# A change to a kernel

A Trainium2 kernel in Tile. Each change is traced through the code before it is run; then its result is given, and at the end why.

## The inputs

From the reference program:

~~~python
D_MODEL = 2048
BATCH = 1
SEQ = 512
DEPTH = 1
CONV_WIDTH = D_MODEL // 2
CONV_KERNEL = 31
SSM_WIDTH = D_MODEL // 2
SSM_GROUP = 16
SSM_GROUPS = SSM_WIDTH // SSM_GROUP
SSM_STATE = 64
N_BRANCHES = 2
IN_WIDTH = 2 * CONV_WIDTH + SSM_WIDTH + N_BRANCHES * D_MODEL
PEER_HEADS = 8
PEER_KEYS = 128
PEER_EXPERTS = PEER_KEYS * PEER_KEYS
PEER_QDIM = 256
PEER_HALF = PEER_QDIM // 2
PEER_TOPK = 16
PEER_TOKEN_BLOCK = 128
RMS_EPS = 1e-6
LN_EPS = 1e-5
DT_MIN = 1e-3
DT_MAX = 1e-1
kernel_name = "hybrid_conv_s5_peer_block"
~~~

The reference program's inputs, by name, type and shape:

~~~text
x: float32 [1, 512, 2048]
norm_mix: float32 [1, 2048]
w_in: float32 [1, 2048, 7168]
b_gate: float32 [1, 4096]
conv_w_dw: float32 [1, 31, 1024]
conv_b_dw: float32 [1, 1024]
conv_ln_g: float32 [1, 1024]
conv_ln_b: float32 [1, 1024]
conv_w_out: float32 [1, 1024, 2048]
ssm_a_re: float32 [1, 64, 64]
ssm_a_im: float32 [1, 64, 64]
ssm_log_dt: float32 [1, 64]
ssm_b_re: float32 [1, 64, 64, 16]
ssm_b_im: float32 [1, 64, 64, 16]
ssm_c_re: float32 [1, 64, 16, 64]
ssm_c_im: float32 [1, 64, 16, 64]
ssm_d: float32 [1, 1024]
ssm_w_val: float32 [1, 1024, 2048]
ssm_w_gate: float32 [1, 1024, 2048]
w_out: float32 [1, 2048, 2048]
norm_ffn: float32 [1, 2048]
peer_w_q: float32 [1, 2048, 2048]
peer_sub_keys: float32 [1, 8, 2, 128, 128]
peer_u: float32 [1, 16384, 2048]
peer_v: float32 [1, 16384, 2048]
norm_final: float32 [2048]
~~~

## The kernel

This version passes the check below. Parts that the changes do not touch are left out, as marked.

~~~python
from contextlib import ExitStack, nullcontext
import concourse.bass as bass
import concourse.tile as tile
from concourse import mybir
from concourse._compat import with_exitstack
F32 = mybir.dt.float32
F32R = mybir.dt.float32r
I32 = mybir.dt.int32
U32 = mybir.dt.uint32
AF = mybir.ActivationFunctionType
ALU = mybir.AluOpType
AX = mybir.AxisListType
T = 512
D = 2048
KD = D // 128
NM = 8
HK = 128
TB = 4
NX = 32
NY = 36
V_G1, V_BG, V_CB, V_LG, V_LB, V_DS, V_G2, V_GF, V_TAP = 0, 16, 48, 56, 64, 72, 104, 120, 136
V_END = V_TAP + 8 * 31
C_ID, C_MQ, C_MN, C_MH, C_IO, C_END = 0, 128, 130, 132, 134, 262
GA = 128
GB = 32
REP = 128 // GB
G0 = GA + GB
ND = T - G0
BLKS = [(0, 128), (128, 128), (256, 96)]
NE = 128
LEAD = 24
TAPS = 10
P1 = 2.8
P2 = 4.0
LAG = 6
GM = 1
TAIL = 2
NR = 18
NROW = 2
RLEAD = 1.0
GRP = 4
def _mul(nc, o, a, b):
    nc.vector.tensor_tensor(o, a, b, op=ALU.mult)
def _sub(nc, o, a, b):
    nc.vector.tensor_tensor(o, a, b, op=ALU.subtract)
def _add(nc, o, a, b):
    nc.vector.tensor_tensor(o, a, b, op=ALU.add)
def _ts(nc, o, a, s1, s2, op0, op1):
    nc.vector.tensor_scalar(o, a, s1, s2, op0=op0, op1=op1)
MAGIC = 12582912.0
def _round(nc, o, a, mulby):
    _ts(nc, o, a, mulby, MAGIC, ALU.mult, ALU.add)
    _ts(nc, o, o, MAGIC, None, ALU.subtract, ALU.bypass)
def _horner(nc, o, z, cs):
    _ts(nc, o, z, cs[0], cs[1], ALU.mult, ALU.add)
    for c in cs[2:]:
        _mul(nc, o, o, z)
        _ts(nc, o, o, c, None, ALU.add, ALU.bypass)
def _exp(nc, o, x, t, ti):
    k, r, p, w = t
    _ts(nc, x, x, -110.0, 89.0, ALU.max, ALU.min)
    _round(nc, k, x, 1.44269504088896341)
    nc.vector.scalar_tensor_tensor(r, k, -0.693359375, x, op0=ALU.mult, op1=ALU.add)
# ... lines 64 to 75 left out
    for e in (r, w):
        _ts(nc, e, e, 127.0, None, ALU.add, ALU.bypass)
        nc.vector.tensor_copy(ti, e)
        nc.vector.tensor_scalar(ti, ti, 23, None, op0=ALU.logical_shift_left)
        _mul(nc, p if e is r else o, p, ti.bitcast(F32))
    yield 5
def _sincos(nc, s, c, x, t):
# ... lines 83 to 112 left out
def _pair_rows(nc, i, j, p, t, u):
    _ts(nc, t, p, 8.0, 3.5, ALU.max, ALU.subtract)
    _ts(nc, t, t, 0.125, -1.0, ALU.mult, ALU.add)
    _ts(nc, t, t, MAGIC, MAGIC, ALU.add, ALU.subtract)
    nc.vector.scalar_tensor_tensor(i, p, 64.0, t, op0=ALU.subtract, op1=ALU.max)
    _ts(nc, t, i, 1.0, 8.0, ALU.min, ALU.mult)
    nc.vector.scalar_tensor_tensor(u, i, 8.0, t, op0=ALU.mult, op1=ALU.add)
    _sub(nc, u, p, u)
    _ts(nc, j, u, 0.0, None, ALU.max, ALU.bypass)
@with_exitstack
def kernel_body(ctx, tc, xT, vecs, cst, w_in, conv_w_out, w_vg, w_out, w_q, keysT,
                      sprm, sb_ch, sb_st, sc_st, gffn, gfin, peer_u, peer_ut, peer_v, peer_vt, out):
    nc = tc.nc
    MS = bass.MemoryType
    const = ctx.enter_context(tc.tile_pool(name="const", bufs=1))
    dram = ctx.enter_context(tc.tile_pool(name="dram", bufs=1, space=MS.DRAM))
    wp = ctx.enter_context(tc.tile_pool(name="wp", bufs=2))
    vec = const.tile([128, V_END], F32, name="vec")
    cs = const.tile([128, C_END], F32, name="cs")
    ones = const.tile([128, 128], F32, name="ones")
# ... lines 133 to 135 left out
    d_gate = dram.tile([32, 128, T], F32, name="d_gate")
    d_u = dram.tile([1024, 4, 128], F32, name="d_u")
    d_z = dram.tile([1024, 4, 128], F32, name="d_z")
    d_lb = dram.tile([4, 2, 1024, 64], F32, name="d_lb")
    d_x2 = dram.tile([KD, 128, T], F32, name="d_x2")
    d_p = dram.tile([4, 64, 64], F32, name="d_p")
    d_k = dram.tile([32, 32, 128], F32, name="d_k")
    d_g = dram.tile([ND // 32, NE // GRP, 128, GRP, 32], F32, name="d_g")
    d_eb = dram.tile([GB, 128], I32, name="d_eb")
    d_gb = dram.tile([GB, 128], F32, name="d_gb")
    d_ga = [dram.tile([128, ND], F32, name=f"d_ga{j}") for j in range(LEAD)]
    yst = ExitStack()
    yp = yst.enter_context(tc.tile_pool(name="yp", bufs=NY, side="right"))
    tp = yst.enter_context(tc.tile_pool(name="tp", bufs=2, side="right"))
    xst = ExitStack()
    xp = xst.enter_context(tc.tile_pool(name="xp", bufs=NX))
    pst = ExitStack()
    pp = pst.enter_context(tc.tile_pool(name="pp", bufs=1, space=MS.PSUM))
    def blk(name, dt=F32, pool=None):
        return (pool or yp).tile([128, T], dt, name=name, tag="blk")
    def blks(name, n, dt=F32, pool=None):
        return [blk(f"{name}{i}", dt, pool) for i in range(n)]
    def tmp(name, tag="tmpa"):
        return tp.tile([128, T], F32, name=name, tag=tag)
    def ps_proj():
        return pp.tile([128, T], F32, name="ps", tag="proj", bufs=4)
    def split(hi, lo, src, eng=None):
        ins = nc.scalar.copy(hi, src).ins
        (eng or nc.vector).tensor_tensor(lo, src, hi.bitcast(F32), op=ALU.subtract)
        return ins
    def load_w(src, eng=None, shape=(1024,)):
        raw = wp.tile([128, *shape], F32, name="wraw", tag="wraw", bufs=4)
        nc.sync.dma_start(raw, src)
        hi = wp.tile([128, *shape], F32R, name="whi", tag="whi", bufs=3)
        lo = wp.tile([128, *shape], F32R, name="wlo", tag="wlo", bufs=3)
        split(hi, lo, raw, eng)
        return hi, lo
    def proj_steps(ps, srcs, ah, al, eng=None, side=0.0):
        nk = 8 * len(srcs)
        for k in range(nk):
            if k % 8 == 0:
                hi, lo = load_w(srcs[k // 8], eng[k // 8] if isinstance(eng, tuple) else eng)
                if side:
                    pump(side)
            sl = slice(k % 8 * 128, k % 8 * 128 + 128)
            nc.tensor.matmul(ps, hi[:, sl], al[k], start=k == 0, stop=False)
            nc.tensor.matmul(ps, hi[:, sl], ah[k], start=False, stop=False)
            nc.tensor.matmul(ps, lo[:, sl], ah[k], start=False, stop=k == nk - 1)
            yield
    def proj(ps, srcs, ah, al, eng=None, side=0.0, mid=None):
        for _ in proj_steps(ps, srcs, ah, al, eng, side):
            if mid:
                mid()
    def full(w, m):
        return [w[m, :, :1024], w[m, :, 1024:]]
    def colsum(*accs):
        ps = pp.tile([128, T], F32, name="pstat", tag="pstat", bufs=1)
        for i, a in enumerate(accs):
            nc.tensor.matmul(ps, ones, a, start=i == 0, stop=i == len(accs) - 1)
        return ps
    def rstd_of(r, ps, inv_n, eps):
        v, t = blks("rs", 2)
        _ts(nc, v, ps, inv_n, eps, ALU.mult, ALU.add)
        nc.scalar.sqrt(t, v)
        nc.vector.reciprocal(r, t)
        _mul(nc, t, r, r)
        _mul(nc, t, t, v)
        _ts(nc, t, t, -0.5, 1.5, ALU.mult, ALU.add)
        _mul(nc, r, r, t)
    def sq_acc(sacc, x, first, eng=None, tag="tmpa"):
        if first:
            nc.scalar.activation(sacc, x, AF.Square)
        else:
            sq = tmp("sq", tag)
            nc.scalar.activation(sq, x, AF.Square)
            (eng or nc.gpsimd).tensor_tensor(sacc, sacc, sq, op=ALU.add)
    def gsplit(hi, lo, x, gcol):
        g = vec[:, gcol:gcol + 1]
        ins = nc.scalar.activation(hi, x, AF.Copy, scale=g).ins
        nc.vector.scalar_tensor_tensor(lo, x, g, hi.bitcast(F32), op0=ALU.mult, op1=ALU.subtract)
        return ins
    rstd1 = const.tile([128, T], F32, name="rstd1", tag="rstd")
    hh, hl = blks("hh", KD, F32R, xp), blks("hl", KD, F32R, xp)
# ... lines 219 to 221 left out
    for k in range(KD):
        nc.sync.dma_start(xs[k], xT[k * 128:(k + 1) * 128, :])
        last_x = gsplit(hh[k], hl[k], xs[k], V_G1 + k)
        for f in first:
            next(f)
    nc.gpsimd.dma_start(cs, cst)
    sacc1 = blks("sacc", 2)
    with tc.issue_after(last_x):
        for k in range(KD):
            p = k % 3 == 2
            sq_acc(sacc1[p], xs[k], k in (0, 2), nc.gpsimd if p else nc.vector, "tmpb" if p else "tmpa")
    def cmul(o_r, o_i, xr, xi, yr, yi, u, v, eng=None):
        e = eng or nc.vector
        e.tensor_tensor(u, xr, yr, op=ALU.mult)
        e.tensor_tensor(v, xi, yi, op=ALU.mult)
        e.tensor_tensor(o_r, u, v, op=ALU.subtract)
        e.tensor_tensor(u, xr, yi, op=ALU.mult)
        e.tensor_tensor(v, xi, yr, op=ALU.mult)
        e.tensor_tensor(o_i, u, v, op=ALU.add)
    def sized(ops, n):
        for k in ops:
            yield k * max(0.6 * n / 512 + 0.07, 0.22)
    def zoh(prm, n, nx, nm):
# ... lines 245 to 247 left out
        ti = yp.tile([128, T], I32, name=nm + "i", tag="blk")[:, :n]
# ... lines 249 to 254 left out
        for l in range(nx):
            _ts(nc, th[:, n + 32 * l:n + 32 * l + 32], th[:, :n], float(4 << l), None, ALU.mult, ALU.bypass)
        _mul(nc, li, a_re, lr)
        yield from sized(_exp(nc, rho, li, t4, ti), n)
# ... lines 259 to 265 left out
        nc.vector.reciprocal(iv, ta)
        _ts(nc, x1, lr, 1.0, None, ALU.subtract, ALU.bypass)
        _mul(nc, ta, x1, a_re)
        _mul(nc, tb, li, a_im)
# ... lines 270 to 277 left out
    def v16(a):
        return a.rearrange("p (t h) -> p t h", h=16)
    def load_blks(nm, src, n):
        o = blks(nm, src.shape[1])
        for i, t in enumerate(o):
            nc.gpsimd.dma_start(t[:, :n], src[:, i])
        return o
    rho4 = const.tile([128, 32], F32, name="rho4")
    ew = const.tile([128, 2, 224], F32, name="ew")
    bst, clx = [], []
    def param_rows(srcs):
        pt = pp.tile([128, T], F32, name="pt", tag="pstat", bufs=1)
        for v, a in enumerate(srcs):
            nc.tensor.transpose(pt[:32, v * 128:(v + 1) * 128], a, ident)
        pv = blk("pv")
        nc.scalar.copy(pv[:32], pt[:32])
        nc.gpsimd.dma_start(d_p.rearrange("v (t q) s -> t v (q s)", q=2), pv[:32].rearrange("p (v n) -> p v n", v=4))
        pc = blks("pc", 4)
        for v in (2, 3, 0, 1):
            for g in range(8):
                q = nc.sync if v > 1 else nc.gpsimd
                q.dma_start(pc[v][16 * g:16 * g + 16].rearrange("p (c s) -> p c s", c=8),
                            d_p[v].rearrange("(c g) s -> g c s", g=8)[g, None].to_broadcast([16, 8, 64]))
        return pc
    def ssm_params():
# ... lines 303 to 308 left out
        def bc16(a):
            return a[:, :, None].to_broadcast([128, 32, 16])
# ... lines 311 to 314 left out
        yield 3.6
        clx.append(load_blks("cl", sc_st, 512))
        bch = load_blks("bch", sb_ch, 512)
        def power():
            p, n = clx[-1], blks("clk", 2)
            cmul(v16(n[0]), v16(n[1]), v16(p[0]), v16(p[1]), bc16(lr), bc16(li), v16(u5), v16(v5))
            clx.append(n)
            return 3.6
        yield power()
# ... lines 324 to 341 left out
    def conv_block(m):
        pa = ps_proj()
        proj(pa, full(w_in, m), hh, hl, side=P1)
        pb = ps_proj()
        proj(pb, full(w_in, 8 + m), hh, hl, side=P1)
        sg = tmp("sg")
        _mul(nc, sg, pb, rstd1)
        nc.scalar.activation(sg, sg, AF.Sigmoid)
        _mul(nc, sg, sg, rstd1)
        glu.append(blk("glu"))
        _mul(nc, glu[m], pa, sg)
    def conv_taps():
# ... lines 354 to 390 left out
    def u_block(m):
        if m < 4:
            pu = pu4[m]
        else:
            pu = ps_proj()
            proj(pu, full(w_in, 16 + m), hh, hl, side=P1)
        u4 = tmp("u4").rearrange("p (s c) -> p s c", s=4)
        _mul(nc, u4.rearrange("p s c -> p c s"), pu.rearrange("p (c s) -> p c s", s=4),
             rstd1.rearrange("p (c s) -> p c s", s=4))
        nc.gpsimd.dma_start(d_u[m * 128:(m + 1) * 128], u4)
    def gate_block(m):
        pg = ps_proj()
        proj(pg, full(w_in, 24 + m), hh, hl, side=P1)
        g = tmp("g")
        _mul(nc, g, pg, rstd1)
        nc.scalar.activation(g, g, AF.Sigmoid, bias=vec[:, V_BG + m:V_BG + m + 1])
        nc.scalar.dma_start(d_gate[m], g)
    def maskmul(o, i, col):
        nc.scalar.activation(o, i, AF.Copy, scale=cs[:, col:col + 1])
    def t3(t):
        return t.rearrange("p (t c) -> p t c", c=128)
    zq = []
    def ssm_tile(c8):
# ... lines 414 to 422 left out
        ce = [tp.tile([128, 4, 5, 2, 16], F32, name="ce", tag="glu") for _ in range(2)]
# ... lines 424 to 433 left out
        pk = pp.tile([128, T], F32, name="pk", tag="pstat", bufs=1)
# ... lines 435 to 462 left out
        pr = pp.tile([128, 4, 128], F32, name="pr", tag="sre", bufs=1)
        pi = pp.tile([128, 4, 128], F32, name="pi", tag="sim", bufs=1)
# ... lines 465 to 470 left out
        def scan(o, d):
            f = "p t c -> p (t c)"
            nc.vector.tensor_tensor_scan(o.rearrange(f), rp.rearrange(f), d.rearrange(f), 0.0, ALU.mult, ALU.add)
# ... lines 474 to 489 left out
        py = pp.tile([128, 4, 128], F32, name="py", tag="yps", bufs=1)
# ... lines 491 to 496 left out
    def ssm_out(c8, u2, py):
        rows = slice(128 * c8, 128 * c8 + 128)
        z = t3(tmp("z", "tmpb"))
        c0 = V_DS + 4 * c8
        _mul(nc, z, u2, vec[:, c0:c0 + 4, None].to_broadcast([128, 4, 128]))
        _add(nc, z, z, py)
        nc.scalar.activation(z, z, AF.Gelu_apprx_tanh)
        for s in range(4):
            nc.gpsimd.dma_start(d_z[rows, s, :].rearrange("(t p) c -> p t c", p=32), z[32 * s:32 * s + 32])
        yield 1.2
# ... lines 507 to 525 left out
    def pump(us, until=()):
        debt[0] += us
        while debt[0] > 0 and not until:
            c = next(bg, None)
            if c is None:
                return
            debt[0] -= c
# ... lines 533 to 545 left out
    for m in range(NM):
        z = tmp("zf", "tmpb")
        nc.gpsimd.dma_start(z, d_z[m * 128:(m + 1) * 128].rearrange("p s c -> p (s c)"))
        zh.append(blk("zh", F32R))
        zl.append(blk("zl", F32R))
        split(zh[m], zl[m], z)
    sb = []
    for m in range(KD):
        g1 = tp.tile([128, 640], F32, name="g1", tag="glu")[:, :T]
# ... lines 555 to 560 left out
        _mul(nc, sg, pv, sg)
        sb.append(blk("sb", pool=xp))
        _mul(nc, sb[m].rearrange("p (c s) -> p c s", s=4), g1.rearrange("p (c s) -> p c s", s=4),
             sg.rearrange("p (s c) -> p c s", s=4))
    pump(1e9)
    mh, ml = [], []
    for m in range(KD):
# ... lines 568 to 572 left out
        _add(nc, g0, g0, sb[m])
        mh.append(blk("mh", F32R, xp))
        ml.append(blk("ml", F32R, xp))
        split(mh[m], ml[m], g0)
    rstd2 = const.tile([128, T], F32, name="rstd2", tag="rstd")
    sacc = blk("sacc2")
    qh, ql = [], []
    for m in range(KD):
        x2 = tp.tile([128, 640], F32, name="x2", tag="glu")[:, :T]
# ... lines 582 to 585 left out
        nc.gpsimd.dma_start(d_x2[m], x2)
        qh.append(blk("qh", F32R))
        ql.append(blk("ql", F32R))
        gsplit(qh[m], ql[m], x2, V_G2 + m)
        sq_acc(sacc, x2, m == 0, nc.vector)
    xst.close()
    rt = const.tile([128, TB], F32, name="rt")
    def ffn_rstd():
        rstd_of(rstd2, colsum(sacc), 1.0 / D, 1e-6)
        prt = pp.tile([128, T], F32, name="prt", tag="pstat", bufs=1)
        for b in range(TB):
            nc.tensor.transpose(prt[:, b * 128:(b + 1) * 128], rstd2[:, b * 128:(b + 1) * 128], ident)
        nc.scalar.copy(rt, prt.rearrange("p (b t) -> p b t", b=TB)[:, :, 0])
    con2 = ctx.enter_context(tc.tile_pool(name="con2", bufs=1, reuse_waits="tile"))
    hst = ExitStack()
    h2p = hst.enter_context(tc.tile_pool(name="h2p", bufs=1, reuse_waits="tile"))
    h2h = [h2p.tile([128, ND], F32R, name=f"h2h{k}") for k in range(KD)]
    h2l = [h2p.tile([128, ND], F32R, name=f"h2l{k}") for k in range(KD)]
    def h2_tile(k):
        x2 = blk("x2r")
        nc.gpsimd.dma_start(x2[:, :ND], d_x2[k, :, G0:])
        nc.vector.scalar_tensor_tensor(x2[:, :ND], x2[:, :ND], vec[:, V_G2 + k:V_G2 + k + 1], rstd2[:, G0:],
                                       op0=ALU.mult, op1=ALU.mult)
        split(h2h[k], h2l[k], x2[:, :ND])
    scst = ExitStack()
    scp = scst.enter_context(tc.tile_pool(name="scp", bufs=8, reuse_waits="tile"))
    ij = const.tile([128, 2, TB, 8, 16], F32, name="ij")
    gt = const.tile([128, TB, 8, 16], F32, name="gt")
    qts = {}
    def route_proj(m):
        pq = ps_proj()
        proj(pq, full(w_q, m), qh, ql, nc.gpsimd)
        if m == 0:
            ffn_rstd()
        qts[m] = tp.tile([128, 640], F32, name="qt", tag="glu")[:, :T]
        nc.scalar.copy(qts[m], pq)
    def route_half(m):
        kt = tp.tile([128, 128], F32, name="kt", tag="kt")
# ... lines 624 to 626 left out
        if m + 1 < KD:
            route_proj(m + 1)
        qt = qts.pop(m)
        psc = pp.tile([128, TB, 128], F32, name="psc", tag=("sre", "sim")[m % 2], bufs=1)
        for b in range(TB):
            nc.tensor.matmul(psc[:, b, :], qt[:, b * 128:(b + 1) * 128], kt, start=b == 0, stop=b == TB - 1,
                             skip_group_check=True)
        sc = blk("sc", pool=scp)
        for b in range(TB):
            nc.scalar.activation(sc[:, b * 128:(b + 1) * 128], psc[:, b, :], AF.Copy, scale=rt[:, b:b + 1])
        return sc
    def top16(val, idx, src, wk):
        nc.vector.max(val[:, 0:8], src)
        nc.vector.max_index(idx[:, 0:8], val[:, 0:8], src)
        nc.vector.match_replace(wk, val[:, 0:8], src, -3.0e38)
        nc.vector.max(val[:, 8:16], wk)
        nc.vector.max_index(idx[:, 8:16], val[:, 8:16], wk)
    for h in range(8):
        s16 = tp.tile([128, 2, TB, 16], F32, name="s16", tag="s16", bufs=1)
        i16 = tp.tile([128, 2, TB, 16], U32, name="i16", tag="i16", bufs=1)
# ... lines 647 to 654 left out
        if16 = tp.tile([128, 2, TB, 16], F32, name="if16", tag="if16", bufs=1)
        nc.vector.tensor_copy(if16, i16)
        best = tp.tile([128, TB, 16], F32, name="best", tag="best", bufs=1)
        pos = tp.tile([128, TB, 16], U32, name="pos", tag="pos", bufs=1)
        cand = tmp("cand", "tmpb").rearrange("p (b n) -> p b n", b=TB)
        cwk = tmp("cwk", "tmpb").rearrange("p (b n) -> p b n", b=TB)
        def pairs(lo, ia, na, nb):
            o = cand[:, :, lo:lo + na * nb]
            o = o.rearrange("p b (i j) -> p b i j", j=nb) if na > 1 and nb > 1 else o
            x, y = s16[:, 0, :, ia:ia + na], s16[:, 1, :, 0:nb]
            if na > 1 and nb > 1:
                x = x[:, :, :, None].to_broadcast([128, TB, na, nb])
                y = y[:, :, None, :].to_broadcast([128, TB, na, nb])
            elif nb > 1:
                x = x.to_broadcast([128, TB, nb])
            else:
                y = y.to_broadcast([128, TB, na])
            nc.vector.tensor_tensor(o, x, y, op=ALU.add)
# ... lines 673 to 677 left out
        pf = tp.tile([128, 2, TB * 16], F32, name="pf", tag="pf", bufs=1)
        pw = tp.tile([128, 3, TB * 16], F32, name="pw", tag="pw", bufs=1)
# ... lines 680 to 691 left out
    zs = const.tile([128, TB * 8], F32, name="zs")
    def softmax():
        g = gt.rearrange("p b h k -> p (b h) k")
        with tc.issue_after(last_ga[0]):
            nc.scalar.activation(g, g, AF.Exp)
        nc.vector.tensor_reduce(zs, g, axis=AX.X, op=ALU.add)
        nc.vector.reciprocal(zs, zs)
        _mul(nc, g, g, zs[:, :, None].to_broadcast([128, TB * 8, 16]))
    eidx = con2.tile([128, HK], I32, name="eidx")
    eidb = con2.tile([128, GB], I32, name="eidb")
    gtb = con2.tile([128, GB], F32, name="gtb")
    sel = con2.tile([128, GB], F32, name="sel")
    def expert_ids(o, b):
        ef = tmp("ef")[:, :128]
        nc.vector.scalar_tensor_tensor(ef, ij[:, 0, b].rearrange("p h k -> p (h k)"), 128.0,
                                       ij[:, 1, b].rearrange("p h k -> p (h k)"), op0=ALU.mult, op1=ALU.add)
        nc.vector.tensor_copy(o, ef)
    def spread(o, d, src):
        nc.gpsimd.dma_start(d, src[:GB])
        for c in range(REP):
            nc.gpsimd.dma_start(o[c * GB:(c + 1) * GB, :], d[:, c * 32:(c + 1) * 32])
    eid1 = con2.tile([128, HK], I32, name="eid1")
# ... lines 714 to 716 left out
    _add(nc, sel, ident[:, 0:GB], ident[:, GB:2 * GB])
    for c in range(2, REP):
        _add(nc, sel, sel, ident[:, c * GB:(c + 1) * GB])
    scst.close()
    yst.close()
    pst.close()
    pp = ctx.enter_context(tc.tile_pool(name="pp2", bufs=1, space=MS.PSUM, reuse_waits="tile"))
    rp = ctx.enter_context(tc.tile_pool(name="rp", bufs=NR, side="right", reuse_waits="tile"))
    rowp = ctx.enter_context(tc.tile_pool(name="rowp", bufs=1, side="right", reuse_waits="tile"))
    gst = ExitStack()
    gp = gst.enter_context(tc.tile_pool(name="gp", bufs=1, side="right", reuse_waits="tile"))
    def ps_v(shape=(512,)):
        return pp.tile([128, *shape], F32, name="pv", tag="v", bufs=6)
    def ring(name, dt=F32):
        return rp.tile([128, ND], dt, name=name, tag="ring")
    def row(name):
        return rowp.tile([128, D], F32, name=name, tag="row", bufs=NROW)
    last_ga = [None]
    pace = [None]
    def after(ins):
        return tc.issue_after(ins) if ins is not None else nullcontext()
    def dense_u(j, eng=None, mid=None):
        pu = pp.tile([128, ND], F32, name="pu", tag="u", bufs=2)
        proj(pu, full(peer_ut, j), h2h, h2l, eng, mid=mid)
        ga = ring("ga")
        last_ga[0] = nc.scalar.activation(ga, pu, AF.Gelu_apprx_tanh).ins
        if j < LEAD:
            nc.scalar.dma_start(d_ga[j], ga)
        return ga
    tT = [ring(f"tT{i}") for i in range(3)]
    def transp_routes():
        softmax()
        spread(gtb, d_gb, gt[:, 1].rearrange("p h k -> p (h k)"))
        for b in range(1, TB):
            lo = max(G0 - b * 128, 0)
            at = b * 128 + lo - G0
            for i, src in enumerate((ij[:, 0, b], ij[:, 1, b], gt[:, b])):
                pt = ps_v()
                nc.tensor.transpose(pt[:, :128], src.rearrange("p h k -> p (h k)"), ident)
                nc.scalar.copy(tT[i][:, at:at + 128 - lo], pt[:, lo:128])
    stg = []
    hots = {}
    def gate_prep(t0):
        oi = gp.tile([128, 4, 128], F32, name="oi", tag="oi", bufs=4)
        oj = gp.tile([128, 4, 128], F32, name="oj", tag="oj", bufs=4)
        io = cs[:, None, C_IO:C_IO + 128].to_broadcast([128, 4, 128])
        def bt(i):
            return tT[i][:, t0:t0 + 4, None].to_broadcast([128, 4, 128])
        nc.vector.tensor_tensor(oi, io, bt(0), op=ALU.is_equal)
        if t0 // 4 % 3 < GM:
            pace[0] = nc.gpsimd.tensor_tensor(oi, oi, bt(2), op=ALU.mult).ins
        else:
            for t in range(4):
                nc.scalar.activation(oi[:, t], oi[:, t], AF.Copy, scale=tT[2][:, t0 + t:t0 + t + 1])
        nc.vector.tensor_tensor(oj, io, bt(1), op=ALU.is_equal)
        hots[t0] = oi, oj
    def gate_tokens(t0):
        if t0 % 32 == 0:
            stg[:] = [gp.tile([128, 64, 32], F32, name="stg", tag="stg", bufs=4) for _ in range(2)]
        oi, oj = hots.pop(t0)
        pg = ps_v((128, 4))
        for t in range(4):
            nc.tensor.matmul(pg[:, :, t], oi[:, t], oj[:, t], start=t == 0, stop=t == 3, skip_group_check=True)
        u0 = t0 % 32
        for q in range(2):
            nc.scalar.copy(stg[q][:, :, u0:u0 + 4], pg[:, q * 64:(q + 1) * 64, :])
        if u0 == 28:
            for q in range(2):
                nc.sync.dma_start(d_g[t0 // 32, 16 * q:16 * q + 16].rearrange("q i j t -> i q (j t)"),
                                  stg[q].rearrange("p (q j) t -> p q (j t)", j=GRP))
    gars = {}
    def reload(j):
        ga = ring("gar")
        nc.sync.dma_start(ga, d_ga[j])
        return ga
    steps = ND // 4 + 2
    done = [0, 0]
    def gate_steps():
        done[1] += 1
        while done[0] * (LEAD - LAG - TAIL) * KD < steps * done[1] and done[0] < steps:
            if done[0] < steps - 2:
                gate_prep(done[0] * 4)
            if done[0] >= 2:
                gate_tokens(done[0] * 4 - 8)
            done[0] += 1
    def row_rstd(x, scr):
        ss = const.tile([128, 4, 1], F32, name="ss", tag="ss", bufs=2)
        n = x.shape[0]
        nc.scalar.activation(scr, x, AF.Square, accum_out=ss[:n, 1])
        return finish_rstd(ss[:n])
    def finish_rstd(ss):
        _ts(nc, ss[:, 1], ss[:, 1], 1.0 / D, 1e-6, ALU.mult, ALU.add)
        nc.scalar.sqrt(ss[:, 2], ss[:, 1])
        nc.vector.reciprocal(ss[:, 3], ss[:, 2])
        _mul(nc, ss[:, 2], ss[:, 3], ss[:, 3])
        _mul(nc, ss[:, 2], ss[:, 2], ss[:, 1])
        _ts(nc, ss[:, 2], ss[:, 2], -0.5, 1.5, ALU.mult, ALU.add)
        _mul(nc, ss[:, 3], ss[:, 3], ss[:, 2])
        return ss[:, 3]
    def row_norm(o, x, g_dram):
        scr = row("scr")
        n = x.shape[0]
        r = row_rstd(x, scr[:n])
        nc.gpsimd.dma_start(scr, g_dram[None, :].to_broadcast([128, D]))
        nc.vector.scalar_tensor_tensor(o, x, r, scr[:n], op0=ALU.mult, op1=ALU.mult)
    act = con2.tile([128, HK], F32, name="act")
    def gather_row(tab, ids, e):
        g = row("grow")
        with after(pace[0]):
            nc.gpsimd.indirect_dma_start(out=g, out_offset=None, in_=tab,
                                         in_offset=bass.IndirectOffsetOnAxis(ap=ids[:, e:e + 1], axis=0))
        return g
    def gather_block(t0, n, ids, gates, steps):
        xt = [None]
        def load():
            xt[0] = row("xt").rearrange("p (k t) -> p k t", k=KD)
            if n == 128:
                nc.sync.dma_start(xt[0], d_x2[:, :, t0:t0 + 128].rearrange("k p t -> p k t"))
                return
            part = row("xp")[:, :KD * n].rearrange("p (k t) -> p k t", k=KD)
            nc.sync.dma_start(part, d_x2[:, :, t0:t0 + n].rearrange("k p t -> p k t"))
            for c in range(128 // n):
                nc.gpsimd.tensor_copy(xt[0][:, :, c * n:(c + 1) * n], part)
        def turn(scale):
            x2 = rowp.tile([128, D], F32, name="rows0", tag="rows", bufs=1)
            for q in range(4):
                pt = ps_v()
                for k in range(4):
                    nc.tensor.transpose(pt[:, k * 128:(k + 1) * 128], xt[0][:, 4 * q + k], ident)
                nc.scalar.activation(x2[:, q * 512:(q + 1) * 512], pt, AF.Copy, scale=scale)
            return x2
        load()
        for _ in range(4):
            yield
        x = turn(1.0)
        row_norm(x, x, gffn)
        yield
        for tab in (peer_u, peer_v):
            live = gather_row(tab, ids, 0)
            yield
            for i in range(steps):
                g, live = live, gather_row(tab, ids, i + 1) if i + 1 < steps else None
                a = act[:, i:i + 1]
                if tab is peer_u:
                    nc.vector.scalar_tensor_tensor(g, g, 1.0, x, op0=ALU.mult, op1=ALU.mult, accum_out=a)
                else:
                    nc.vector.scalar_tensor_tensor(x, g, a, x, op0=ALU.mult, op1=ALU.add)
                yield
            if tab is peer_u:
                load()
                for _ in range(4):
                    yield
                with after(last_ga[0]):
                    nc.scalar.activation(act[:, :steps], act[:, :steps], AF.Gelu_apprx_tanh)
                _mul(nc, act[:, :steps], act[:, :steps], gates)
                x = turn(1.0 if n == 128 else float(n) / 128)
        if n < 128:
            for _ in range(3):
                yield
            y = row("ysum")
            for q in range(4):
                pt = ps_v()
                nc.tensor.matmul(pt[:n], sel, x[:, q * 512:(q + 1) * 512], start=True, stop=True)
                nc.scalar.copy(y[:n, q * 512:(q + 1) * 512], pt[:n])
            x = y
        row_norm(x[:n], x[:n], gfin)
        nc.sync.dma_start(out[t0:t0 + n, :], x[:n])
        yield
    def gather():
        yield from gather_block(0, GA, eidx, gt[:, 0].rearrange("p h k -> p (h k)"), HK)
        yield from gather_block(GA, GB, eidb, gtb, HK // REP)
    steps_g = 2 * HK + 2 * HK // REP + 4 * (4 + 1) + 4 + 3 + 2
    gth = gather()
    gi = [0, 0.0]
    def pump_rows(n):
        gi[1] += n
        while gi[0] < gi[1]:
            next(gth, None)
            gi[0] += 1
    for j in range(LEAD):
        if j == LEAD - 3:
            gars.update((i, reload(i)) for i in range(GRP))
        dense_u(j, nc.gpsimd if j < 4 else None, gate_steps if j >= LAG else None)
        if j == LAG - 1:
            transp_routes()
        if j >= LAG + 4:
            pump_rows(RLEAD)
    gst.close()
    accp = ctx.enter_context(tc.tile_pool(name="accp", bufs=1, side="right", reuse_waits="tile"))
    vp = ctx.enter_context(tc.tile_pool(name="vp", bufs=3, side="right", reuse_waits="tile"))
    acc = accp.tile([128, KD, ND], F32, name="acc")
    gq = [None]
    last_wh = [None]
    def weigh(j, ga):
        if j % GRP == 0:
            gq[0] = accp.tile([128, ND // 32, GRP, 32], F32, name="gq", tag="gq", bufs=1)
            nc.gpsimd.dma_start(gq[0].rearrange("p b j t -> p b (j t)"),
                                d_g[:, j // GRP].rearrange("b i j t -> i b (j t)"))
        if j < LEAD:
            ga = gars.pop(j) if j in gars else reload(j)
        g3 = ga.rearrange("p (b t) -> p b t", t=32)
        pace[0] = nc.gpsimd.tensor_tensor(g3, gq[0][:, :, j % GRP, :], g3, op=ALU.mult).ins
        wh, wl = ring("wh", F32R), ring("wl", F32R)
        last_wh[0] = split(wh, wl, ga)
        return wh, wl
    tail = {}
    def finish(b, n):
        ost, sqs, gfb = (tail[k] for k in ("ost", "sqs", "gfb"))
        ss = const.tile([128, 4, 1], F32, name="ssf", tag="ssf", bufs=3)[:n]
        nc.vector.tensor_reduce(ss[:, 1], sqs[:n, b], axis=AX.X, op=ALU.add)
        r = finish_rstd(ss)
        for dc in range(4):
            a = ost[:n, b, dc * 512:dc * 512 + 512]
            if dc in (0, 3):
                nc.vector.tensor_scalar(a, a, r, None, op0=ALU.mult)
            else:
                nc.scalar.activation(a, a, AF.Copy, scale=r)
            if dc % 2:
                nc.sync.dma_start(out[G0 + b * 128:G0 + b * 128 + n, dc * 512 - 512:dc * 512 + 512],
                                  ost[:n, b, dc * 512 - 512:dc * 512 + 512])
    def turn_out(dc):
        ost, sqs, gfb = (tail[k] for k in ("ost", "sqs", "gfb"))
        for b, (lo, n) in enumerate(BLKS):
            pt = ps_v()
            for i in range(4):
                nc.tensor.transpose(pt[:n, i * 128:(i + 1) * 128], acc[:, 4 * dc + i, lo:lo + n], ident)
            sq = row("sqj")
            nc.scalar.activation(sq[:n, :512], pt[:n], AF.Square, accum_out=sqs[:n, b, dc:dc + 1])
            _mul(nc, ost[:n, b, dc * 512:(dc + 1) * 512], pt[:n], gfb[:n, dc * 512:(dc + 1) * 512])
            if dc == 3:
                finish(b, n)
    def dense_v(g, dc, ws):
        pcs = []
        if g == 0:
            nc.sync.dma_start(acc[:, 4 * dc:4 * dc + 4], d_x2[4 * dc:4 * dc + 4, :, G0:].rearrange("k p t -> p k t"))
        for p2 in range(GRP // 2):
            raw = vp.tile([128, 2, 512], F32, name="vraw", tag="vraw", bufs=2)
            nc.sync.dma_start(raw, peer_vt[g, dc, p2])
            spare = p2 == 0 and g < LEAD // GRP - 1
            hi, lo = ((wp if spare else vp).tile([128, 2, 512], F32R, name="v" + n, tag=("w" if spare else "v") + n,
                                                 bufs=3) for n in ("hi", "lo"))
            with after(last_wh[0]) if g == 0 and dc else nullcontext():
                split(hi, lo, raw, nc.gpsimd if p2 == 1 else None)
            pcs.append((hi, lo))
        pvs = [ps_v((ND,)) for _ in range(4)]
        for e, i in [(e, i) for e in range(2) for i in range(4)] + [(e, i) for i in range(4) for e in (2, 3)]:
            hi, lo = pcs[e // 2]
            wh, wl = ws[e]
            s = slice(i * 128, (i + 1) * 128)
            nc.tensor.matmul(pvs[i], lo[:, e % 2, s], wh, start=e == 0, stop=False)
            nc.tensor.matmul(pvs[i], hi[:, e % 2, s], wh, start=False, stop=False)
            nc.tensor.matmul(pvs[i], hi[:, e % 2, s], wl, start=False, stop=e == GRP - 1)
        for i in range(4):
            a = acc[:, 4 * dc + i]
            _add(nc, a, pvs[i], a)
        if g == NE // GRP - 1:
            turn_out(dc)
    ngrp = NE // GRP
    ws_next = [weigh(j, None) for j in range(GRP)]
    span = (NE - LEAD) * 2 + LEAD * 1 - 10
    rate = (steps_g - gi[0]) / span
    for g in range(ngrp):
        if g == ngrp - 1:
            while gi[0] < steps_g:
                pump_rows(1)
            hst.close()
            op = ctx.enter_context(tc.tile_pool(name="op", bufs=1, reuse_waits="tile"))
            tail["ost"] = op.tile([128, len(BLKS), D], F32, name="ost")
            tail["sqs"] = op.tile([128, len(BLKS), 4], F32, name="sqs")
            tail["gfb"] = op.tile([128, D], F32, name="gfb")
            nc.gpsimd.dma_start(tail["gfb"], gfin[None, :].to_broadcast([128, D]))
        ws = ws_next
        ws_next = []
        for dc in range(4):
            jn = (g + 1) * GRP + dc
            if jn < NE:
                ga = dense_u(jn) if jn >= LEAD else None
                ws_next.append(weigh(jn, ga))
            dense_v(g, dc, ws)
            pump_rows(min(rate * (2 if LEAD <= jn < NE else 1), steps_g - gi[1]))
def _layout(i):
    import numpy as np
    a = {k: np.asarray(v) for k, v in i.items()}
    def wt(w, K, M):
        return w.reshape(K // 128, 128, M // 128, 128).transpose(2, 1, 0, 3)
    def col(v):
        return v.reshape(-1, 128).T
    o = {}
    o["xT"] = a["x"][0].T
    taps = a["conv_w_dw"][0].reshape(31, 8, 128).transpose(2, 1, 0).reshape(128, 248)
    dsk = np.tile(a["ssm_d"][0].reshape(32, 32).T, (4, 1))
    o["vecs"] = np.concatenate([col(a["norm_mix"][0]), col(a["b_gate"][0]), col(a["conv_b_dw"][0]),
                                col(a["conv_ln_g"][0]), col(a["conv_ln_b"][0]), dsk,
                                col(a["norm_ffn"][0]), col(a["norm_final"]), taps], axis=1)
    p = np.arange(128)
    c = np.zeros((128, C_END), np.float32)
    c[:, C_ID:C_ID + 128] = np.eye(128)
    for q in range(2):
        c[:, C_MQ + q] = p // 64 == q
        c[:, C_MN + q] = -c[:, C_MQ + q]
        c[:, C_MH + q] = (p // 16) % 2 == q
    c[:, C_IO:C_IO + 128] = np.arange(128)
    o["cst"] = c
    o["w_in"] = wt(a["w_in"][0], 2048, 7168).reshape(56, 128, 2048)
    o["conv_w_out"] = wt(a["conv_w_out"][0], 1024, 2048).reshape(16, 128, 1024)
    wv = wt(a["ssm_w_val"][0], 1024, 2048).reshape(16, 128, 1024)
    wg = wt(a["ssm_w_gate"][0], 1024, 2048).reshape(16, 128, 1024)
    o["w_vg"] = np.concatenate([wv, wg], axis=2)
    o["w_out"] = wt(a["w_out"][0], 2048, 2048).reshape(16, 128, 2048)
    o["w_q"] = wt(a["peer_w_q"][0], 2048, 2048).reshape(16, 128, 2048)
    o["keysT"] = a["peer_sub_keys"][0].transpose(3, 0, 1, 2).reshape(128, 16, 128)
    def stl(v):
        return v.reshape(32, 2, 64).transpose(1, 2, 0).reshape(128, 32)
    ld = np.repeat(a["ssm_log_dt"][0][:, None], 64, axis=1)
    o["sprm"] = np.stack([stl(v) for v in (a["ssm_a_re"][0], a["ssm_a_im"][0], ld)], axis=1)
    o["sb_ch"] = np.stack([a[n][0].reshape(8, 8, 64, 16).transpose(1, 3, 0, 2).reshape(128, 512)
                           for n in ("ssm_b_re", "ssm_b_im")], axis=1)
    o["sb_st"] = np.stack([a[n][0].reshape(32, 2, 64, 16).transpose(1, 2, 0, 3).reshape(128, 512)
                           for n in ("ssm_b_re", "ssm_b_im")], axis=1)
    o["sc_st"] = np.stack([a[n][0].reshape(32, 2, 16, 64).transpose(1, 3, 0, 2).reshape(128, 512)
                           for n in ("ssm_c_re", "ssm_c_im")], axis=1)
    o["gffn"] = a["norm_ffn"][0]
    o["gfin"] = a["norm_final"]
    o["peer_ut"] = a["peer_u"][0].reshape(128, 128, 16, 128).transpose(1, 3, 2, 0).reshape(128, 128, 2048)
    o["peer_u"] = a["peer_u"][0]
    o["peer_v"] = a["peer_v"][0]
    o["peer_vt"] = a["peer_v"][0].reshape(128, 32, 2, 2, 4, 512).transpose(1, 4, 2, 0, 3, 5)
    return {k: np.ascontiguousarray(v) for k, v in o.items()}
_INS = ["xT", "vecs", "cst", "w_in", "conv_w_out", "w_vg", "w_out", "w_q", "keysT", "sprm", "sb_ch", "sb_st",
        "sc_st", "gffn", "gfin", "peer_u", "peer_ut", "peer_v", "peer_vt"]
_OUTS = [((512, 2048), "float32")]
def kernel(**inputs):
    import numpy as _np
    import concourse.bacc as _bacc
    import concourse.tile as _tile
    from concourse import mybir as _mybir
    from concourse.bass_utils import run_bass_kernel_spmd as _run
    laid = _layout(inputs)
    nc = _bacc.Bacc("TRN2", target_bir_lowering=False, num_devices=1)
    arrays, args = {}, []
    for name in _INS:
        a = laid[name]
        arrays[f"in_{name}_dram"] = a
        args.append(nc.dram_tensor(f"in_{name}_dram", a.shape, _mybir.dt.from_np(a.dtype), kind="ExternalInput").ap())
    for i, (shape, dtype) in enumerate(_OUTS):
        dt = _mybir.dt.from_np(_np.dtype(dtype))
        args.append(nc.dram_tensor(f"out_{i}_dram", shape, dt, kind="ExternalOutput").ap())
    with _tile.TileContext(nc) as tc:
        kernel_body(tc, *args)
    r = _run(nc, [arrays], core_ids=[0])
    return r.results[0]["out_0_dram"].reshape(1, 512, 2048)
~~~

## The check

Each version is built for the chip and then run in the instruction-level simulator with its race detector on. The run must end, and the outputs must be finite and agree with the reference within bounds. A version can fail by a data race, a semaphore race, a deadlock, NaN or inf, wrong values, a read of memory that it has not written, or a refusal by the build. The simulator fills memory that was never written with NaN and refuses most reads of bytes that still belong to an earlier tile. Tile gives a tile its slot at its first write; tiles of one tag take their slots in the order in which the code first writes them, while other ready work may be reordered; a deadlock over slots is found when the kernel is built. The race detector takes semaphore waits and drains, with what follows from them, as order. Queue order serves between TensorE's matmuls and transposes, except in the row-tile case below; on another engine it does not order a compute instruction's write after an earlier compute instruction's read, whatever the distance. It also counts as data races, when nothing orders them, two engines on one PSUM bank and 32-partition quadrant, reads included; two matmuls from different row tiles of one tiling mode into one bank and quadrant; and two Pool instructions in which different Q7 cores both read or both write the same 16 partitions, the cores being counted from each operand's start partition. A wait on an engine's compute instruction covers its earlier compute instructions. Most reads of SBUF or PSUM bytes last written under another tensor's name are refused, padding included.

## Change 1, to the kernel above

~~~diff
--- before.py
+++ after.py
@@ -36,8 +36,10 @@
 GM = 1
 TAIL = 2
 NR = 18
-NROW = 2
-RLEAD = 1.0
+NROW = 3
+RLEAD = 1.5
+RV = 1.0
+UPOOL = 10
 GRP = 4
 def _mul(nc, o, a, b):
     nc.vector.tensor_tensor(o, a, b, op=ALU.mult)
@@ -159,15 +161,24 @@
         return tp.tile([128, T], F32, name=name, tag=tag)
     def ps_proj():
         return pp.tile([128, T], F32, name="ps", tag="proj", bufs=4)
+    pace = [None]
     def split(hi, lo, src, eng=None):
         ins = nc.scalar.copy(hi, src).ins
-        (eng or nc.vector).tensor_tensor(lo, src, hi.bitcast(F32), op=ALU.subtract)
+        low = (eng or nc.vector).tensor_tensor(lo, src, hi.bitcast(F32), op=ALU.subtract)
+        if eng is nc.gpsimd:
+            pace[0] = low.ins
         return ins
-    def load_w(src, eng=None, shape=(1024,)):
-        raw = wp.tile([128, *shape], F32, name="wraw", tag="wraw", bufs=4)
+    rings = {"raw": [(wp, 4)], "hi": [(wp, 3)], "lo": [(wp, 3)]}
+    turn_of = dict.fromkeys(rings, 0)
+    def part(kind, dt=F32R):
+        slots = [(p, n) for p, n in rings[kind] for _ in range(n)]
+        p, n = slots[turn_of[kind] % len(slots)]
+        turn_of[kind] += 1
+        return p.tile([128, 1024], dt, name="w" + kind, tag="w" + kind, bufs=n)
+    def load_w(src, eng=None):
+        raw = part("raw", F32)
         nc.sync.dma_start(raw, src)
-        hi = wp.tile([128, *shape], F32R, name="whi", tag="whi", bufs=3)
-        lo = wp.tile([128, *shape], F32R, name="wlo", tag="wlo", bufs=3)
+        hi, lo = part("hi"), part("lo")
         split(hi, lo, raw, eng)
         return hi, lo
     def proj_steps(ps, srcs, ah, al, eng=None, side=0.0):
@@ -732,7 +743,6 @@
     def row(name):
         return rowp.tile([128, D], F32, name=name, tag="row", bufs=NROW)
     last_ga = [None]
-    pace = [None]
     def after(ins):
         return tc.issue_after(ins) if ins is not None else nullcontext()
     def dense_u(j, eng=None, mid=None):
@@ -846,30 +856,38 @@
                 nc.scalar.activation(x2[:, q * 512:(q + 1) * 512], pt, AF.Copy, scale=scale)
             return x2
         load()
-        for _ in range(4):
+        for _ in range(3):
             yield
         x = turn(1.0)
         row_norm(x, x, gffn)
+        todo = [(tab, e) for tab in (peer_u, peer_v) for e in range(steps)]
+        live = []
+        def ahead():
+            if todo:
+                tab, e = todo.pop(0)
+                live.append(gather_row(tab, ids, e))
+        ahead()
+        ahead()
         yield
-        for tab in (peer_u, peer_v):
-            live = gather_row(tab, ids, 0)
+        for i in range(steps):
+            if i == steps - 2:
+                load()
+            else:
+                ahead()
+            g = live.pop(0)
+            nc.vector.scalar_tensor_tensor(g, g, 1.0, x, op0=ALU.mult, op1=ALU.mult, accum_out=act[:, i:i + 1])
             yield
-            for i in range(steps):
-                g, live = live, gather_row(tab, ids, i + 1) if i + 1 < steps else None
-                a = act[:, i:i + 1]
-                if tab is peer_u:
-                    nc.vector.scalar_tensor_tensor(g, g, 1.0, x, op0=ALU.mult, op1=ALU.mult, accum_out=a)
-                else:
-                    nc.vector.scalar_tensor_tensor(x, g, a, x, op0=ALU.mult, op1=ALU.add)
-                yield
-            if tab is peer_u:
-                load()
-                for _ in range(4):
-                    yield
-                with after(last_ga[0]):
-                    nc.scalar.activation(act[:, :steps], act[:, :steps], AF.Gelu_apprx_tanh)
-                _mul(nc, act[:, :steps], act[:, :steps], gates)
-                x = turn(1.0 if n == 128 else float(n) / 128)
+        with after(last_ga[0]):
+            nc.scalar.activation(act[:, :steps], act[:, :steps], AF.Gelu_apprx_tanh)
+        _mul(nc, act[:, :steps], act[:, :steps], gates)
+        x = turn(1.0 if n == 128 else float(n) / 128)
+        ahead()
+        yield
+        for i in range(steps):
+            ahead()
+            g = live.pop(0)
+            nc.vector.scalar_tensor_tensor(x, g, act[:, i:i + 1], x, op0=ALU.mult, op1=ALU.add)
+            yield
         if n < 128:
             for _ in range(3):
                 yield
@@ -885,7 +903,7 @@
     def gather():
         yield from gather_block(0, GA, eidx, gt[:, 0].rearrange("p h k -> p (h k)"), HK)
         yield from gather_block(GA, GB, eidb, gtb, HK // REP)
-    steps_g = 2 * HK + 2 * HK // REP + 4 * (4 + 1) + 4 + 3 + 2
+    steps_g = 2 * HK + 2 * HK // REP + 16
     gth = gather()
     gi = [0, 0.0]
     def pump_rows(n):
@@ -896,7 +914,7 @@
     for j in range(LEAD):
         if j == LEAD - 3:
             gars.update((i, reload(i)) for i in range(GRP))
-        dense_u(j, nc.gpsimd if j < 4 else None, gate_steps if j >= LAG else None)
+        dense_u(j, nc.gpsimd if j < UPOOL else None, gate_steps if j >= LAG else None)
         if j == LAG - 1:
             transp_routes()
         if j >= LAG + 4:
@@ -905,19 +923,25 @@
     accp = ctx.enter_context(tc.tile_pool(name="accp", bufs=1, side="right", reuse_waits="tile"))
     vp = ctx.enter_context(tc.tile_pool(name="vp", bufs=3, side="right", reuse_waits="tile"))
     acc = accp.tile([128, KD, ND], F32, name="acc")
+    for kind in rings:
+        rings[kind].append((vp, 2))
+        turn_of[kind] = 0
     gq = [None]
     last_wh = [None]
+    def load_gates(g):
+        gq[0] = accp.tile([128, ND // 32, GRP, 32], F32, name="gq", tag="gq", bufs=1)
+        nc.gpsimd.dma_start(gq[0].rearrange("p b j t -> p b (j t)"), d_g[:, g].rearrange("b i j t -> i b (j t)"))
     def weigh(j, ga):
-        if j % GRP == 0:
-            gq[0] = accp.tile([128, ND // 32, GRP, 32], F32, name="gq", tag="gq", bufs=1)
-            nc.gpsimd.dma_start(gq[0].rearrange("p b j t -> p b (j t)"),
-                                d_g[:, j // GRP].rearrange("b i j t -> i b (j t)"))
+        if j == 0:
+            load_gates(0)
         if j < LEAD:
             ga = gars.pop(j) if j in gars else reload(j)
         g3 = ga.rearrange("p (b t) -> p b t", t=32)
         pace[0] = nc.gpsimd.tensor_tensor(g3, gq[0][:, :, j % GRP, :], g3, op=ALU.mult).ins
         wh, wl = ring("wh", F32R), ring("wl", F32R)
         last_wh[0] = split(wh, wl, ga)
+        if j % GRP == GRP - 1 and j + 1 < NE:
+            load_gates(j // GRP + 1)
         return wh, wl
     tail = {}
     def finish(b, n):
@@ -950,22 +974,17 @@
         if g == 0:
             nc.sync.dma_start(acc[:, 4 * dc:4 * dc + 4], d_x2[4 * dc:4 * dc + 4, :, G0:].rearrange("k p t -> p k t"))
         for p2 in range(GRP // 2):
-            raw = vp.tile([128, 2, 512], F32, name="vraw", tag="vraw", bufs=2)
-            nc.sync.dma_start(raw, peer_vt[g, dc, p2])
-            spare = p2 == 0 and g < LEAD // GRP - 1
-            hi, lo = ((wp if spare else vp).tile([128, 2, 512], F32R, name="v" + n, tag=("w" if spare else "v") + n,
-                                                 bufs=3) for n in ("hi", "lo"))
             with after(last_wh[0]) if g == 0 and dc else nullcontext():
-                split(hi, lo, raw, nc.gpsimd if p2 == 1 else None)
+                hi, lo = load_w(peer_vt[g, dc, p2], nc.gpsimd if p2 == 1 else None)
             pcs.append((hi, lo))
         pvs = [ps_v((ND,)) for _ in range(4)]
         for e, i in [(e, i) for e in range(2) for i in range(4)] + [(e, i) for i in range(4) for e in (2, 3)]:
             hi, lo = pcs[e // 2]
             wh, wl = ws[e]
-            s = slice(i * 128, (i + 1) * 128)
-            nc.tensor.matmul(pvs[i], lo[:, e % 2, s], wh, start=e == 0, stop=False)
-            nc.tensor.matmul(pvs[i], hi[:, e % 2, s], wh, start=False, stop=False)
-            nc.tensor.matmul(pvs[i], hi[:, e % 2, s], wl, start=False, stop=e == GRP - 1)
+            s = slice(e % 2 * 512 + i * 128, e % 2 * 512 + (i + 1) * 128)
+            nc.tensor.matmul(pvs[i], hi[:, s], wh, start=e == 0, stop=False)
+            nc.tensor.matmul(pvs[i], hi[:, s], wl, start=False, stop=False)
+            nc.tensor.matmul(pvs[i], lo[:, s], wh, start=False, stop=e == GRP - 1)
         for i in range(4):
             a = acc[:, 4 * dc + i]
             _add(nc, a, pvs[i], a)
@@ -973,12 +992,11 @@
             turn_out(dc)
     ngrp = NE // GRP
     ws_next = [weigh(j, None) for j in range(GRP)]
-    span = (NE - LEAD) * 2 + LEAD * 1 - 10
-    rate = (steps_g - gi[0]) / span
+    rate = (steps_g - gi[0] - RV * LEAD) / (NE - LEAD - 4)
     for g in range(ngrp):
         if g == ngrp - 1:
-            while gi[0] < steps_g:
-                pump_rows(1)
+            for _ in gth:
+                pass
             hst.close()
             op = ctx.enter_context(tc.tile_pool(name="op", bufs=1, reuse_waits="tile"))
             tail["ost"] = op.tile([128, len(BLKS), D], F32, name="ost")
@@ -989,11 +1007,13 @@
         ws_next = []
         for dc in range(4):
             jn = (g + 1) * GRP + dc
+            n = 0 if jn >= NE else rate if jn >= LEAD else RV
             if jn < NE:
                 ga = dense_u(jn) if jn >= LEAD else None
                 ws_next.append(weigh(jn, ga))
+            pump_rows(n / 2)
             dense_v(g, dc, ws)
-            pump_rows(min(rate * (2 if LEAD <= jn < NE else 1), steps_g - gi[1]))
+            pump_rows(n / 2)
 def _layout(i):
     import numpy as np
     a = {k: np.asarray(v) for k, v in i.items()}
@@ -1040,7 +1060,7 @@
     o["peer_ut"] = a["peer_u"][0].reshape(128, 128, 16, 128).transpose(1, 3, 2, 0).reshape(128, 128, 2048)
     o["peer_u"] = a["peer_u"][0]
     o["peer_v"] = a["peer_v"][0]
-    o["peer_vt"] = a["peer_v"][0].reshape(128, 32, 2, 2, 4, 512).transpose(1, 4, 2, 0, 3, 5)
+    o["peer_vt"] = a["peer_v"][0].reshape(128, 32, 2, 2, 4, 512).transpose(1, 4, 2, 0, 3, 5).reshape(32, 4, 2, 128, 1024)
     return {k: np.ascontiguousarray(v) for k, v in o.items()}
 _INS = ["xT", "vecs", "cst", "w_in", "conv_w_out", "w_vg", "w_out", "w_q", "keysT", "sprm", "sb_ch", "sb_st",
         "sc_st", "gffn", "gfin", "peer_u", "peer_ut", "peer_v", "peer_vt"]
~~~

### Trace

1. Diff, in order.
- Constants: NROW 3, RLEAD 1.5, RV 1.0, UPOOL 10.
- `pace` moves above `split`, and a Pool `split` now stores its instruction there.
- `load_w` takes tiles from `part`, which rotates over `rings` (tags wraw, whi, wlo). The `shape` argument goes.
- `gather_block`: two gathers ahead, `load()` inside the u loop, 3 yields instead of 4.
- `steps_g`, `UPOOL`.
- `rings` gains `(vp, 2)`. `gq` is loaded at the end of a group.
- `dense_v` uses `load_w`, has new slices and a new matmul order.
- `rate`, draining of `gth`, and pumping in two halves.
- `peer_vt` is reshaped to (32,4,2,128,1024).

2. Names. `pace` is defined before every `split` call. `part` the function and `part` inside `load` do not meet, because the latter is local to `load`. `n` in the last loop is a local of the kernel function, while every nested function that uses `n` has its own or, like `load`, takes that of `gather_block`. `after` is defined before `dense_v`. Printed callers of `load_w` pass only a source and an engine. Some lines are left out (568-572 and conv parts), so a `shape=` there cannot be seen and is not assumed.

3. Space per partition, right side, against the old version.
- Old, last phase: acc 16×352×4 = 22528, gq 11×4×32×4 = 5632, vp 8×4096 = 32768, rows 2×8192 = 16384. Sum 77312.
- New: 22528 + 5632 + vp 6×4096 = 24576 + rows 3×8192 = 24576. Sum 77312, the same number.
- Gate phase, new: gp is oi and oj 8×2048 = 16384 plus stg 4×8192 = 32768, and with rows 24576 that makes 73728, below 77312. The left side still holds wp, con2, const and h2p in both phases.
- Last group: op takes 24576 + 48 + 8192 bytes, while h2p frees 32×1408 = 45056. Everything fits where the old version did.

4. The weight rotation. Before `vp` opens, `slots` for raw is wp four times and for hi and lo wp three times, so each call gets wp with bufs 4 or 3, as before. After it, raw has 6 entries (0-3 wp, 4-5 vp) and hi/lo 5 (0-2 wp, 3-4 vp). Setting `turn_of` to 0 only picks the pool; slots still wait on the tile that holds them. Does a consumer keep more tiles than exist? `dense_v` holds two hi and two lo until its matmuls; five exist. `dense_u` uses one pair for 8 k steps, then the next. Every hi or lo holder is freed by matmuls, and every raw holder by its `split`, written earlier in the code than the next claimant, so no cycle arises.

5. Layout. `peer_v` is (128 p, 32 g, 2 p2, 2 e, 4 dc, 512), and the transpose gives (g, dc, p2, p, e, 512). Its last two dims fold into 1024, so column e*512 + c is what `s = e % 2 * 512 + i * 128` picks. For e=3, i=3: columns 896 to 1024 of pcs[1], in bounds. `raw` [128,1024] matches `peer_vt[g, dc, p2]`.

6. PSUM flags. For each i the first matmul is e=0 hi·wh with `start=True`; the others have start False, and the last, e=3 lo·wh, has stop. The four pvs are separate tiles in separate banks (352×4 = 1408 bytes each). The Trainium skill's PSUM page says a first_mm clears the bits of its own bank and quadrants, so interleaved groups in distinct banks stay safe. The three products are the same as before.

7. Gather order, block 0, steps=128. Before the u loop: gathers u0 and u1. At i=0: gather u2, use u0. At i=125: gather u127, use u125. At i=126: `load()`, use u126, live = [u127]. At i=127: gather v0, live = [u127, v0], pop u127. After it: v1, live = [v0, v1]. v loop i=0: gather v2, use v0. At i=125: v127; at 126 and 127 todo is empty. Each pop returns the right row, and `act[:, i]` pairs with it.

8. Row slots, n=128. At i=0: u0, u1, u2 hold three slots. xt and scr were last read by the turn and the norm, both earlier. At i=126: u126, u127 and xt make three. v0 takes u126's slot. v1 after the turn: u127's, since its use is earlier. v2: xt's, read by the turn earlier. Nothing waits on later code.

9. Row slots, n=32, i=30. Tiles held: u30, u31. `load()` first writes `part` (u29's slot), then xt by Pool `tensor_copy`. Question: does xt need a fourth slot? Yes: u30, u31 and part fill three, and u30's only reader stands after `load()` in the code. That reader is a Vector instruction on g and x, needing gather u30 and the row norm, both earlier, and nothing of xt. It is ready work and may be scheduled while the copy waits. It frees a slot, xt takes it, the four copies run, part frees, then v0 follows in tag order. Does a Pool order block it? Gather u30 hangs on `pace[0]` of an earlier time, and no gather that u30 or u31 needs follows the copy. The wait ends with one out-of-order step, not a cycle. A builder that refused it would have to take all work strictly in code order, while other ready work may be reordered.

10. The start of block 1: xt and part with at most the scr of block 0's last norm held; three slots. The end: ysum, then scr, two slots. The tag "rows" has one slot. The second `turn` writes it after all u uses of x, written earlier. Block 1's first `turn` waits for the output DMA of block 0, also earlier.

11. `pace`. `after(pace[0])` adds an edge from the gather to a Pool instruction traced earlier, either the gate multiply, the weigh multiply or a Pool split. A Pool split waits on its raw load and a wlo slot, freed by earlier matmuls. Can those matmuls need the later gather? They were traced before it, and the only backward wait is step 9's, satisfied by a Vector instruction with no link to them. No cycle. The full-tile operands of these Pool instructions start at partition 0, so core ranges agree.

12. `gq`. `load_gates(0)` at j=0; `load_gates(g+1)` follows the multiply of j%4==3, the last reader of the old tile. With bufs=1 the DMA waits for that reader. At j=127 none is issued. `d_g` was filled by `gate_steps` in the dense loop: 88+2 steps against (24-6-2)×16 = 256 calls, so it is complete before `weigh(0)`. `weigh(4)` reads the g=1 tile.

13. Pumping. Lead: 14×1.5 = 21 steps. Block yields: 3+1+128+1+128+1 = 262, and 32-row block 3+1+32+1+32+3+1 = 73. The total is 335 against 336; an exhausted generator is covered by `next(gth, None)`. `for _ in gth` ends it before `hst.close()` and before `turn_out` uses rows. At step 21 only block 0's u loop runs, with `eidx` ready; `gtb` was spread at j=5. A `turn` between `weigh` and `dense_v` takes "v" tiles before pvs, each released by its scalar copy.

14. UPOOL 10 only moves the subtraction of j 4..9 to Pool on SBUF operands, legal there; results are alike. `with after(last_wh[0])` now also covers the raw DMA, but the edge concerns only instructions on the scalar engine, which is that instruction's engine.

15. Weighing. Slices, gather pairing, flags, space and names all hold. The riskiest new access is the xt write at i=30 of the 32-token block, closed by `g = live.pop(0)` and its Vector use, which need nothing of xt. A deadlock there or an unseen `shape=` caller is what remains. The forecast is a pass.

Verdict before the run: it passes the check (chance of passing: 84 in 100).

### Result

The version passed the check. It also gave the right result on a Trainium2 chip.

## Why change 1 passed

A near version was refused by the build:

~~~text
ValueError: only gpsimd can initiate dmas that cast (dtypes that differ, or float32r to float32r), but attempted to cast in_=AP(tensor=DRamTensorHandle(name='in_w_in_dram', shape=VecI64([56, 128, 2048]), dtype=dt.float32r, base_partition=0, manual_sbuf_range=None, manual_base_name=None, donated_from=None), offset=4194304, ap=[[2048, 128], [1, 1024]], const_val=None, runtime_checks=(), dep_tracking_offset=None) to out=AP(tensor=Tile(name='wlo_168', shape=VecI64([128, 1024]), dtype=dt.float32r, base_partition=0, manual_sbuf_range=None, manual_base_name=None, donated_from=None), offset=0, ap=[[1024, 128], [1, 1024]], const_val=None, runtime_checks=(), dep_tracking_offset=None)
[cut]
~~~

From that version to this one (the hunks that bear on the fault; 4 others are left out):

~~~diff
--- before.py
+++ after.py
@@ -171,9 +169,16 @@
             pace[0] = low.ins
         return ins
-    def load_w(src, eng=None, shape=(1024,)):
-        lo = wp.tile([128, *shape], F32R, name="wlo", tag="wlo", bufs=NWR)
-        nc.sync.dma_start(lo, src.bitcast(F32R))
-        hi = wp.tile([128, *shape], F32R, name="whi", tag="whi", bufs=10 - NWR)
-        split(hi, lo, lo.bitcast(F32), eng)
+    rings = {"raw": [(wp, 4)], "hi": [(wp, 3)], "lo": [(wp, 3)]}
+    turn_of = dict.fromkeys(rings, 0)
+    def part(kind, dt=F32R):
+        slots = [(p, n) for p, n in rings[kind] for _ in range(n)]
+        p, n = slots[turn_of[kind] % len(slots)]
+        turn_of[kind] += 1
+        return p.tile([128, 1024], dt, name="w" + kind, tag="w" + kind, bufs=n)
+    def load_w(src, eng=None):
+        raw = part("raw", F32)
+        nc.sync.dma_start(raw, src)
+        hi, lo = part("hi"), part("lo")
+        split(hi, lo, raw, eng)
         return hi, lo
     def proj_steps(ps, srcs, ah, al, eng=None, side=0.0):
@@ -967,9 +975,6 @@
             nc.sync.dma_start(acc[:, 4 * dc:4 * dc + 4], d_x2[4 * dc:4 * dc + 4, :, G0:].rearrange("k p t -> p k t"))
         for p2 in range(GRP // 2):
-            lo = vp.tile([128, 2, 512], F32R, name="vlo", tag="vlo", bufs=NVR)
-            nc.sync.dma_start(lo, peer_vt[g, dc, p2].bitcast(F32R))
-            hi = vp.tile([128, 2, 512], F32R, name="vhi", tag="vhi", bufs=6 - NVR)
             with after(last_wh[0]) if g == 0 and dc else nullcontext():
-                split(hi, lo, lo.bitcast(F32), nc.gpsimd if p2 == 1 else None)
+                hi, lo = load_w(peer_vt[g, dc, p2], nc.gpsimd if p2 == 1 else None)
             pcs.append((hi, lo))
         pvs = [ps_v((ND,)) for _ in range(4)]
~~~

`part` defaults to `dt=F32R`, so the place that could most easily have broken is the tile that receives the weight DMA. `raw = part("raw", F32)` overrides the default, and `nc.sync.dma_start(raw, src)` then moves F32 DRAM data into an F32 tile. F32R is first written by compute instructions, `nc.scalar.copy(hi, src)` and the subtraction into `lo`, so no DMA casts.

The near version had no raw tile. It ran `nc.sync.dma_start(lo, src.bitcast(F32R))` into a `wlo` tile of F32R. The message names exactly that pair, `in_w_in_dram` read as float32r and `wlo_168`, and states the rule: only gpsimd may start a DMA that casts, float32r to float32r included. The Trainium skill's DMA page agrees: a float32r destination always casts, and a cast needs the GpSimd queue. The near `dense_v` had the same form, `nc.sync.dma_start(lo, peer_vt[g, dc, p2].bitcast(F32R))`. It would likely be refused too (not run, since the build stopped earlier). Here it also goes through `load_w`.

The slot order holds as well. In the 32-token block at i=30, `load()` stands before the use of u30. That use needs only g, x and `act`, so it can free the slot that xt waits for.

The trace in hindsight. Steps 7 to 9 carried the forecast by following gathers and row slots. No step tested the dtype of the weight DMA. Step 5 compares only the shape of `raw` with `peer_vt`, so the risk that the near version shows was left unexamined.

Step 12 is false in "(24-6-2)×16 = 256 calls": `gate_steps` runs for j 6 to 23, 18×16 = 288 calls. 256 is the pace divisor, and all 90 steps are done by call 254, so its conclusion stands.

Step 9 leaned on ready work being reordered and left a doubt about the builder; the pass settles that no slot deadlock arises. It also settles step 2's doubt about an unseen `shape=` caller.

To carry over. When a change routes weight loads through a helper whose tiles default to float32r, check the dtype of each DMA's source and destination as well as the shape: on the sync queue a float32r destination counts as a cast and is refused.
